# A change to a kernel

A Trainium2 kernel in raw Bass. Each change is traced through the code before it is run; then its result is given, and at the end why.

## The inputs

From the reference program:

~~~python
D_MODEL = 1024
BATCH = 1
SEQ = 256
DEPTH = 2
D_FF = 2816
A_HEADS = 8
A_KV_HEADS = 2
A_HEAD_DIM = 64
WINDOW = 128
A_BLOCK = 128
B_HEADS = 4
B_KEY_DIM = 128
B_VAL_DIM = 128
B_CHUNK = 64
C_HEADS = 16
C_Q_RANK = 256
C_KV_RANK = 256
C_NOPE = 64
C_ROPE = 32
C_V = 64
C_QBLOCK = 128
ROPE_THETA = 10000.0
LN_EPS = 1e-5
RMS_EPS = 1e-6
DEEPNORM_ALPHA = (2 * DEPTH) ** 0.25
DEEPNORM_BETA = (8 * DEPTH) ** -0.25
N_EVEN = (DEPTH + 1) // 2
N_ODD = DEPTH // 2
N_SUB = 3
A_Q_W = A_HEADS * A_HEAD_DIM
A_KV_W = A_KV_HEADS * A_HEAD_DIM
B_K_W = B_HEADS * B_KEY_DIM
B_V_W = B_HEADS * B_VAL_DIM
HYB_SPLITS = (A_Q_W, A_KV_W, A_KV_W, B_K_W, B_K_W, B_K_W, B_V_W, B_V_W)
HYB_IN = sum(HYB_SPLITS)
HYB_OUT = A_Q_W + B_V_W
MLA_DOWN = C_Q_RANK + C_KV_RANK + C_ROPE
F32 = jnp.float32
kernel_name = 'hybrid_swa_hgrn2_mla_macaron_deepnorm_adaln'
_drawn_inputs = setup_inputs
def setup_inputs(seed: int = 0) -> dict:
    key = jax.random.key(seed)
    ks = jax.random.split(key, 24)
    nrm = lambda k, shape, s: jax.random.normal(k, shape, F32) * s
    d = D_MODEL
    return {
        'x': nrm(ks[0], (BATCH, SEQ, d), 1.0),
        'c': nrm(ks[1], (BATCH, d), 1.0),
        'positions': jnp.broadcast_to(jnp.arange(SEQ, dtype=jnp.int32), (BATCH, SEQ)),
        'ada_w': nrm(ks[2], (DEPTH, d, N_SUB * 3 * d), 0.1 * d ** -0.5),
        'ada_b': nrm(ks[3], (DEPTH, N_SUB * 3 * d), 0.01),
        'ln_g': 1.0 + nrm(ks[4], (DEPTH, N_SUB, d), 0.01),
        'ln_b': nrm(ks[5], (DEPTH, N_SUB, d), 0.01),
        'ffn_w_gate': nrm(ks[6], (DEPTH, 2, d, D_FF), d ** -0.5),
        'ffn_w_up': nrm(ks[7], (DEPTH, 2, d, D_FF), d ** -0.5),
        'ffn_w_down': nrm(ks[8], (DEPTH, 2, D_FF, d), DEEPNORM_BETA * D_FF ** -0.5),
        'hyb_w_in': nrm(ks[9], (N_EVEN, d, HYB_IN), d ** -0.5),
        'hyb_w_out': nrm(ks[10], (N_EVEN, HYB_OUT, d), DEEPNORM_BETA * HYB_OUT ** -0.5),
        'attn_sink': nrm(ks[11], (N_EVEN, A_HEADS), 0.5),
        'hgrn_lb_logits': nrm(ks[12], (DEPTH + 1, B_K_W), 0.1),
        'hgrn_norm_w': 1.0 + nrm(ks[13], (N_EVEN, B_HEADS, B_VAL_DIM), 0.01),
        'mla_w_down': nrm(ks[14], (N_ODD, d, MLA_DOWN), d ** -0.5),
        'mla_q_norm': 1.0 + nrm(ks[15], (N_ODD, C_Q_RANK), 0.01),
        'mla_kv_norm': 1.0 + nrm(ks[16], (N_ODD, C_KV_RANK), 0.01),
        'mla_w_uq': nrm(ks[17], (N_ODD, C_Q_RANK, C_HEADS * (C_NOPE + C_ROPE)), C_Q_RANK ** -0.5),
        'mla_w_ukv': nrm(ks[18], (N_ODD, C_KV_RANK, C_HEADS * (C_NOPE + C_V)), C_KV_RANK ** -0.5),
        'mla_w_out': nrm(ks[19], (N_ODD, C_HEADS * C_V, d), DEEPNORM_BETA * (C_HEADS * C_V) ** -0.5),
    }
def setup_inputs(seed=0):
    import zlib
    import numpy as np
    out = dict(_drawn_inputs(seed))
    spreads = {}
    factors = {'ada_b': 6.899,
     'attn_sink': 8.0,
     'hgrn_lb_logits': 8.0,
     'hgrn_norm_w': 8.0,
     'mla_q_norm': 8.0,
     'mla_kv_norm': 8.0}
    for name, (base, spread) in spreads.items():
        noise = np.random.default_rng([zlib.crc32(name.encode()), seed]).standard_normal(out[name].shape)
        drawn = base * np.exp(spread * noise) if base else spread * noise
        out[name] = jnp.asarray(drawn.astype(out[name].dtype))
    for name, factor in factors.items():
        out[name] = (out[name] * factor).astype(out[name].dtype)
    return out
~~~

## The kernel

This version passes the check below. Parts that the changes do not touch are left out, as marked.

~~~python
import math
from contextlib import ExitStack
import numpy as np
import concourse.bass as bass
from concourse import mybir
F32 = mybir.dt.float32
F32R = mybir.dt.float32r
I32 = mybir.dt.int32
ALU = mybir.AluOpType
ACT = mybir.ActivationFunctionType
AX = mybir.AxisListType
P = 128
D = 1024
SEQ = 256
DFF = 2816
KD = D // P
NT = SEQ // P
# ... lines 18 to 25 left out
RING = 6
RAW = 3
SLOT = 2048
# ... lines 29 to 31 left out
def build(nc, A, out):
# ... lines 33 to 40 left out
    with ExitStack() as ctx:
        def sb(name, shape, dt=F32):
            return ctx.enter_context(nc.sbuf_tensor(name, shape, dt))
        def sem(name):
            return ctx.enter_context(nc.semaphore(name))
        w_raw = sb("w_raw", [P, RAW, SLOT])
        w_hi = sb("w_hi", [P, RING, SLOT], F32R)
        w_lo = sb("w_lo", [P, RING, SLOT], F32R)
        x = sb("x", [P, NT, D])
        hT_hi = sb("hT_hi", [P, KD, SEQ], F32R)
        hT_lo = sb("hT_lo", [P, KD, SEQ], F32R)
        gate_row = sb("gate_row", [P, D])
        spare_row = sb("spare_row", [P, D])
        c_row = sb("c_row", [P, D])
# ... lines 55 to 73 left out
        ada_raw = [arena[:, n:n + D] for n in (0, 1024, 2048, 4096, 5120, 6144)]
# ... lines 75 to 122 left out
        m_o = sb("m_o", [P, NT, D])
# ... lines 124 to 136 left out
        gate_dram = nc.dram_tensor("gate_scratch", (6, D), F32, kind="Internal").ap()
# ... lines 138 to 141 left out
        raw_full = [sem(f"raw_full{i}") for i in range(RAW)]
        hi_ready = sem("hi_ready")
        lo_ready = [sem(f"lo_ready{i}") for i in range(RING)]
        slot_free = [sem(f"slot_free{i}") for i in range(RING)]
        ada_full = [sem(f"ada_full{i}") for i in range(ADA_RING)]
        piece_done = sem("piece_done")
        consts_in = sem("consts_in")
        cond_in = sem("cond_in")
        cond_spread = sem("cond_spread")
# ... lines 151 to 156 stand in the diff
        head_f = sem("head_f")
        head_hi = sem("head_hi")
        head_h = sem("head_h")
        head_full = [sem(f"head_full{a}") for a in range(HEAD)]
# ... lines 161 to 166 stand in the diff
        mods_ready = sem("mods_ready")
        gate_ready = sem("gate_ready")
        gu_done = sem("gu_done")
        silu_done = sem("silu_done")
        hid_ready = sem("hid_ready")
        hid_tr = sem("hid_tr")
# ... lines 173 to 241 left out
        STAGE_PIECES = {0: (HEAD, 64), 2: (64, 100), 3: (100, 136), 5: (136, 144)}
# ... lines 243 to 249 left out
        def pieces_done(n):
            return n - sum(a < n for a in COLUMN)
        COLUMN = (1,)
        head_raw = [arena[:, n:n + D] for n in (7168, 8192, 9216)] + [gate_row[:, :]]
        head_raw += [m_o[:, h, :] for h in range(2)] + ada_raw
        head_raw += head_raw[0:4]
# ... lines 256 to 261 stand in the diff
            if s == 0 and i < BACK:
                return (Y[0][0], Y[0][1], Y[1][0], Y[1][1], G[0], G[1])[i]
            return G[i % 2]
        def up_slot(s, c, k):
            if s == 0 and c < 3:
                return c + 3 * (k // 4)
# ... lines 268 to 280 left out
            c, t = UNITS[i]
            if i < 17:
                return [] if t else [3 * (c + 1) + 1] if i else [3, 4]
            return {17: [30, 31], 18: [32], 19: [33]}.get(i, [])
        def pieces_of(s):
            if s not in STAGE_PIECES:
# ... lines 287 to 293 stand in the diff
            else:
                counts = [0 if i in (10, 17) else 4 if i == 11 else 2 for i in range(1, 20)]
            n = {}
            for i, count in enumerate(counts):
                n[1 + i] = range(a, a + count)
                a += count
# ... lines 300 to 307 left out
        FREES = {("proj", 3): 0, ("kT", 0): 2, ("proj", 6): 4, ("proj", 8): 6, ("A", 0): 8, ("A", 2): 10, ("A", 6): 12}
        def hybrid_plan():
# ... lines 310 to 313 left out
            yield from (("A", 0), ("M", 0), ("hi", 11), ("ln", 1), ("Y", 2), ("proj", 10), ("Z", 2), ("A", 1), ("O", 0),
                        ("M", 1), ("Y", 3), ("lo", 11), ("Z", 3), ("hi", 12), ("proj", 11), ("A", 2), ("O", 1), ("M", 2),
                        ("Y", 4))
            yield from attention_step(0, 8)
            yield from (("lo", 12), ("A", 3), ("O", 2), ("M", 3), ("Z", 4), ("Y", 5), ("hi", 13), ("proj", 12))
            yield from attention_step(1, 8)
            yield from (("O", 3), ("Z", 5), ("A", 4), ("M", 4), ("Y", 6))
            yield from attention_step(2, 8)
            yield from (("lo", 13), ("A", 5), ("O", 4), ("M", 5), ("Y", 7), ("hi", 14))
            yield from attention_step(3, 8)
            yield from (("Z", 6), ("Z", 7), ("proj", 13), ("hg", 0), ("hg", 1), ("A", 6), ("O", 5), ("M", 6))
            yield from attention_step(4, 8)
            yield from (("lo", 14), ("A", 7), ("O", 6), ("M", 7), ("hi", 15))
# ... lines 327 to 382 left out
        def mla_width(n):
            if n in (1, 2):
                return (7 * M_CQ, M_CQ)[n - 1]
            return (768, 1024)[(n + 1) % 2] if 3 <= n < MOUT else SLOT
# ... lines 387 to 389 left out
        def slot_size(j):
# ... lines 391 to 393 left out
            return SLOT
# ... lines 395 to 420 left out
        def entry_count(quarters, s, t):
            return (s - 1) * (len(quarters[0]) + len(quarters[1])) + t * len(quarters[0])
        def turned(k):
            n = k // 4 * 2 + k % 2
            return slice(n * P, (n + 1) * P)
        block = ctx.enter_context(nc.Block())
# ... lines 427 to 439 stand in the diff
                if a < HEAD:
                    if a >= 12:
                        piece_used(a - 12)
                    sp.dma_start(head_raw[a], A["ada_w"][s, n]).then_inc(head_full[a], 16)
                    return
                piece_used(a - ADA_RING if a - ADA_RING >= HEAD else 6 + a % ADA_RING)
                sp.dma_start(ada_raw[a % ADA_RING], A["ada_w"][s, n]).then_inc(ada_full[a % ADA_RING], 16)
            def piece_used(a):
                if a in COLUMN:
                    sp.wait_ge(piece_col, COLUMN.index(a) + 1)
                else:
                    sp.wait_ge(piece_done, pieces_done(a + 1))
            def first_half(q, c):
                j, h = 3 * (q // 2) + c, q % 2
                if j >= RAW and h == 0:
                    sp.wait_ge(lo_half, j - RAW + 1)
                elif j >= RAW:
# ... lines 457 to 467 stand in the diff
                    first, end = STAGE_PIECES[s]
                    ahead = 2 if s == last_sub else ADA_RING
                    def behind_lo(n):
                        if base[s] + n + RAW < ALL_SLOTS:
                            load(base[s] + n + RAW)
                    def behind_piece(a):
# ... lines 474 to 488 stand in the diff
                        behind_piece(first + 4)
                    else:
                        if s != 3:
                            sp.wait_ge(n_ready, 2 * s)
                        for a in range(first, min(first + ahead, end)):
                            ada_piece(a)
                    pieces = pieces_of(s)
                    for i in range(BACK if s == 0 else 0, 20):
                        if i == 18:
                            behind_lo(31)
# ... lines 499 to 501 left out
                        for n in mid_slots(i):
                            behind_lo(n)
                        if i == 0:
                            behind_lo(2)
                        for n in end_slots(i):
                            if n != 31:
                                behind_lo(n)
                        for a in todo[2:]:
                            behind_piece(a)
                    behind_lo(34)
                else:
                    if kind == "mla":
                        with nc.allow_non_contiguous_dma(reason="few words"):
                            for v, w in enumerate((A["mla_q_norm"], A["mla_kv_norm"])):
                                sp.dma_start(norm_col[:, 2 * v:2 * v + 2], w[0].rearrange("(k p) -> p k", p=P))\
                                    .then_inc(mla_in, 16)
                    for j in range(base[s] + RAW + 2, base[s + 1] + RAW + 2):
                        load(j)
            sp.wait_ge(x_ready, 2 * last_sub + 1)
            sp.dma_start(out[0, 0:P, :], x[:, 0, :]).then_inc(out_done, 16)
            for half in range(2):
                c = slice(half * 512, half * 512 + 512)
                sp.wait_ge(x_ready, 2 * last_sub + 2 + half)
                sp.dma_start(out[0, P:2 * P, c], x[:, 1, c]).then_inc(out_done, 16)
            sp.wait_ge(out_done, 48)
        @block.gpsimd
        def _(pool):
# ... lines 529 to 532 left out
            def gate_load(s):
                if s > 0:
                    pool.wait_ge(n_ready, 2 * s)
                pool.wait_ge(gate_out, 16 * (s + 1))
                pool.dma_start(gate_row[:, :], gate_dram[s:s + 1, :].broadcast_to([P, D])).then_inc(gate_ready, 16)
            step(nc.gpsimd.memset(ident[:, :], 0.0))
            step.wait()
            nc.gpsimd.affine_select(out=ident[:, :], in_=ident[:, :], compare_op=ALU.not_equal, fill=1.0,
                                    base=0, pattern=[[-1, P]], channel_multiplier=1).then_inc(ident_ready, 1)
# ... lines 542 to 551 stand in the diff
                    if subs[s][0] == "hyb":
                        pool.wait_ge(o_ready, 4)
                    elif subs[s][0] == "mla":
                        pool.wait_ge(o_ready, O0 + 4)
                    if s > 0:
                        pool.wait_ge(x_ready, 2 * s)
                    for v, w in enumerate((A["ln_g"], A["ln_b"])):
                        pool.dma_start(ln_rows[:, v, :], w[l, sub:sub + 1, :].broadcast_to([P, D]))\
# ... lines 560 to 567 left out
            for s, (kind, _, _) in enumerate(subs):
# ... lines 569 to 574 left out
                if kind == "hyb":
# ... lines 576 to 578 left out
                    pool.dma_start(pos_row, A["positions"].broadcast_to([P, SEQ])).then_inc(mix_in, 16)
                    with nc.allow_non_contiguous_dma(reason="256 words"):
                        pool.dma_start(pos_col[:, :], A["positions"][0].rearrange("(t p) -> p t", p=P))\
                            .then_inc(mix_in, 16)
                    pool.dma_start(sink_cols[:, :], A["attn_sink"].broadcast_to([P, 8])).then_inc(mix_in, 16)
# ... lines 584 to 598 left out
                    for stage, m in hybrid_plan():
# ... lines 600 to 611 left out
                        elif stage == "hg" and m == 1:
                            pool.wait_ge(hA_done, 7)
                            pool.dma_start(norm_row, A["hgrn_norm_w"].rearrange("o h n -> o (h n)").broadcast_to([P, 512]))\
# ... lines 615 to 634 left out
                                                    neg_half[:, 0:1].broadcast_to([P, 2]), ALU.pow).then_inc(rms_ready, 1)
                ln_tail(s)
        @block.scalar
        def _(act):
            def split_hi(j0, parts=(0, 1)):
                if j0 >= ALL_SLOTS:
# ... lines 641 to 649 stand in the diff
                        act.wait_ge(proj_done, P0 + free_by_piece(old))
# ... lines 651 to 659 stand in the diff
                if t == 0:
                    act.wait_ge(mods_ready, s)
                act.wait_ge(h_ready, 4 * u)
                own, other = entry_count(ENTRY_ACT, s, t), entry_count(ENTRY_DVE, s, t)
                for q in range(4):
                    if q in ENTRY_ACT[t]:
# ... lines 666 to 676 left out
                    nc.scalar.activation(hT_hi[:, 2 * q:2 * q + 2, t * P:(t + 1) * P],
                                         scratch[:, q * 256:q * 256 + 256].rearrange("p (k n) -> p k n", k=2), ACT.Copy)\
                        .then_inc(h_hi_ready, 1)
            def attention_exp(m):
                act.wait_ge(s_max, m + 1)
                for a in range(2):
# ... lines 683 to 695 stand in the diff
                    act.wait_ge(raw_first[j], 16)
                else:
                    act.wait_ge(raw_full[j % RAW], 16 * (j // RAW + 1))
                part = slice(h * SLOT // 2, (h + 1) * SLOT // 2)
# ... lines 700 to 705 stand in the diff
                else:
                    act.wait_ge(n_tr, 4)
                for t in range(NT):
                    area, n = (scratch, scratch2)[t], 2 * q + t + 1
                    for k in (2 * q, 2 * q + 1):
                        op = nc.scalar.activation(area[:, k * P:(k + 1) * P], first_block(t, k), ACT.Identity,
                                                  bias=mod_B[:, 0, k:k + 1], scale=mod_G[:, 0, k:k + 1])
                    op.then_inc(head_f, 1)
                    act.wait_ge(head_f, n)
                    op = nc.scalar.activation(hT_hi[:, 2 * q:2 * q + 2, t * P:(t + 1) * P],
                                              area[:, 2 * q * P:(2 * q + 2) * P].rearrange("p (k n) -> p k n", k=2), ACT.Copy)
                    if q < 3:
# ... lines 718 to 724 stand in the diff
                    def silu(i):
                        act.wait_ge(gu_done, ffn_units[s] + i + 1)
                        if s == 0 and 2 <= i < BACK:
                            act.wait_ge(hid_ready, i - 1)
                        nc.scalar.activation(sg[:, i % 2, :], unit_bank(s, i)[:, 0:CW], ACT.Silu).then_inc(silu_done, 1)
                    def take_hi(i):
# ... lines 731 to 743 stand in the diff
                            silu(i)
                            take_hi(i - 1)
                            split_hi(5 + i)
                        take_hi(5)
                        split_hi(11)
                    for i in range(BACK if s == 0 else 0, LAST + 1):
                        silu(i)
                        if i == 0:
                            enter(s, 1)
                        for n in mid_slots(i):
                            split_hi(base[s] + n)
                        if i == 20:
                            split_hi(base[s] + 34)
                        take_hi(i)
                        for n in end_slots(i):
                            split_hi(base[s] + n)
                if kind == "mla":
                    for stage, m in mla_plan():
                        if stage == "enter":
                            enter(s, 1)
                        elif stage in ("split", "hi"):
                            split_hi(base[s] + m[0], m[1:])
# ... lines 766 to 771 left out
                        elif stage in ("kv_out", "cq_out"):
# ... lines 773 to 776 left out
                            nc.scalar.activation(c_nat[:, t, M_FIRST[v]:M_FIRST[v] + width], bank[:, 0:width], ACT.Copy)                                .then_inc(c_out, 1)
                            nc.scalar.activation(bank[:, 256:512] if v else cq_square[t], bank[:, 0:256], ACT.Square,
                                                 accum_out=ssq[:, 2 * t + v:2 * t + v + 1]).then_inc(proj_read, 1)
                        elif stage == "cn":
# ... lines 781 to 784 left out
                            for n in range(2):
                                k = 2 * v + n
                                op = nc.scalar.activation(hT_hi[:, k, t * P:(t + 1) * P], c_bank(t, v)[:, n * P:(n + 1) * P],
                                                          ACT.Copy, scale=norm_col[:, k:k + 1])
                            op.then_inc(c_hi, 1)
                        elif stage == "uq":
# ... lines 791 to 796 left out
                            nc.scalar.activation(q_nat[:, t, :, :], mla_bank(stage, m)[:, 0:384].rearrange("p (h n) -> p h n", h=4),
                                                 ACT.Copy, scale=rms[:, 2 * t:2 * t + 1]).then_inc(proj_read, 1)
                        elif stage == "ukv":
# ... lines 800 to 807 left out
                            nc.scalar.activation(k_nat[:, t, :, 0:64], kv[:, :, 0:64], ACT.Copy, scale=own)
                            nc.scalar.activation(v_nat[g][:, t, :].rearrange("p (h n) -> p h n", h=4), kv[:, :, 64:128],
                                                 ACT.Copy, scale=own).then_inc(proj_read, 1)
# ... lines 811 to 821 left out
                        elif stage == "V":
# ... lines 823 to 825 left out
                            for a in range(2):
                                h = 4 * g + 2 * p + a
                                op = nc.scalar.activation(m_o[:, t, h * 64:h * 64 + 64], banks[5][:, a * 64:a * 64 + 64],
                                                          ACT.Copy, scale=rden[:, m % 4, a:a + 1])
                            op.then_inc(o_att, 1)
                        elif stage == "owin":
# ... lines 832 to 835 left out
                            nc.scalar.activation(hT_hi[:, 4 * half:4 * half + 4, t * P:(t + 1) * P],
                                                 banks[6 + t][:, :].rearrange("p (k n) -> p k n", k=4), ACT.Copy)\
                                .then_inc(o_hi, 1)
                if kind == "hyb":
                    for stage, m in hybrid_plan():
# ... lines 841 to 843 left out
                        elif stage in ("split", "hi"):
                            split_hi(base[s] + m)
# ... lines 846 to 851 left out
                        elif stage == "proj" and m < 13:
# ... lines 853 to 856 left out
                            if g == 0:
                                kk = bank[:, 0:128].rearrange("p (g n) -> p g n", g=2)
                                for c in range(2):
                                    nc.scalar.activation(k_dup[:, t, :, c * 64:c * 64 + 64], kk, ACT.Copy)
                                op = nc.scalar.activation(va[:, t, :], bank[:, 128:256], ACT.Copy)
                            elif g == 1:
                                op = nc.scalar.activation(hv[:, t, :], bank[:, :], ACT.Copy)
# ... lines 864 to 867 left out
                            elif g == 5:
                                op = nc.scalar.activation(qT[:, 2 * t:2 * t + 2, :], pair, ACT.Copy, scale=0.125)
                            else:
                                op = nc.scalar.activation(hg_gate[0], bank[:, :], ACT.Copy)
# ... lines 872 to 898 left out
                        elif stage == "P":
# ... lines 900 to 902 left out
                            nc.scalar.activation(win_pT[:, m % 2, :], banks[4][:, :], ACT.Copy).then_inc(pT_ready, 1)
                        elif stage == "V":
# ... lines 905 to 907 left out
                            for a in range(2):
                                h = 2 * p + a
                                op = nc.scalar.activation(o_win[:, t, h * 64:h * 64 + 64],
                                                          banks[1][:, a * 64:a * 64 + 64], ACT.Copy,
# ... lines 912 to 916 left out
                        elif stage == "hT":
                            act.wait_ge(o_tr, m + 2)
                            nc.scalar.activation(hT_hi[:, 4:8, m * P:(m + 1) * P],
                                                 banks[6 + m][:, :].rearrange("p (k n) -> p k n", k=4), ACT.Copy)\
                                .then_inc(o_hi, 1)
                        elif stage == "owin":
                            act.wait_ge(o_tr, OWIN[m] + 1)
                            nc.scalar.activation(hT_hi[:, 0:4, m * P:(m + 1) * P],
                                                 banks[(5, 2)[m]][:, :].rearrange("p (k n) -> p k n", k=4), ACT.Copy)\
                                .then_inc(o_hi, 1)
                if s < last_sub:
                    enter(s + 1, 0)
                    split_hi(base[s + 1] + 2)
        @block.vector
        def _(dve):
            step = Count(dve, dve_step)
            def split_lo(j0, parts=(0, 1)):
                if j0 >= ALL_SLOTS:
                    return
# ... lines 936 to 942 stand in the diff
            def ada_piece(a):
                if a < HEAD:
                    dve.wait_ge(head_full[a], 16)
                else:
                    dve.wait_ge(ada_full[a % ADA_RING], 16 * ((a - HEAD) // ADA_RING + 1))
                raw = head_raw[a] if a < HEAD else ada_raw[a % ADA_RING]
                nc.vector.scalar_tensor_tensor(out=raw, in0=raw, scalar=1.0, in1=c_row[:, :], op0=ALU.mult, op1=ALU.mult,
                                               accum_out=mod_col[:, a:a + 1]).then_inc(piece_done, 1)
                s, n = divmod(a, PIECES)
                if s > 0 and n == HEAD - 1:
                    mods(s)
                if n == PIECES - 1:
                    gate_cols(s)
# ... lines 956 to 991 left out
                added(s, 1)
                norm(s, 1, None if early else lambda: entry_lo(s + 1, 0, 3))
            def of_pieces(tile, s, first, count, each=1):
                return tile[:, s * PIECES + first:s * PIECES + first + (count - 1) * each + 1:each]
            ada_bias = cols[:, 108:252]
            def mods_of_first(q):
# ... lines 998 to 1003 stand in the diff
                    nc.vector.scalar_tensor_tensor(out=mod_G[:, 0, 1:2], in0=of_pieces(mod_col, 0, 3, 1), scalar=1.0,
                                                   in1=of_pieces(ada_bias, 0, 3, 1), op0=ALU.add, op1=ALU.add)
                else:
                    nc.vector.scalar_tensor_tensor(out=mod_G[:, 0, j], in0=of_pieces(mod_col, 0, 4 * q + 1, 2, 2), scalar=1.0,
                                                   in1=of_pieces(ada_bias, 0, 4 * q + 1, 2, 2), op0=ALU.add, op1=ALU.add)
                nc.vector.tensor_tensor(mod_B[:, 0, j], of_pieces(mod_col, 0, 4 * q, 2, 2),
                                        of_pieces(ada_bias, 0, 4 * q, 2, 2), ALU.add).then_inc(first_mods, 1)
            def split_lo_half(q, c):
                j, h = 3 * (q // 2) + c, q % 2
                dve.wait_ge((hi_half, hi_ready)[h], j + 1)
                part = slice(h * SLOT // 2, (h + 1) * SLOT // 2)
                nc.vector.tensor_tensor(w_lo[:, j, part], w_raw[:, j % RAW, part], w_hi[:, j, part].bitcast(F32), ALU.subtract)\
                    .then_inc((lo_half, lo_ready[j])[h], 1)
# ... lines 1017 to 1365 left out
                        t, half = m
                        out_lo(O0 + 2 * half + t, 4 * half, banks[6 + t], t)
            def out_lo(n, k0, bank, t):
                dve.wait_ge(o_hi, n + 1)
                hi = hT_hi[:, k0:k0 + 4, t * P:(t + 1) * P]
                nc.vector.tensor_tensor(hT_lo[:, k0:k0 + 4, t * P:(t + 1) * P],
# ... lines 1372 to 1378 stand in the diff
                mods_of_first(q)
                split_lo_half(q, 0)
                for t in range(NT):
                    area = (scratch, scratch2)[t]
                    if q < 3:
                        dve.wait_ge(head_hi, 2 * q + t + 1)
                    else:
                        dve.wait_ge(h_hi_ready, 4 * t + 4)
                    op = nc.vector.tensor_tensor(hT_lo[:, 2 * q:2 * q + 2, t * P:(t + 1) * P],
                                                 area[:, 2 * q * P:(2 * q + 2) * P].rearrange("p (k n) -> p k n", k=2),
                                                 hT_hi[:, 2 * q:2 * q + 2, t * P:(t + 1) * P].bitcast(F32), ALU.subtract)
                    if q < 3:
# ... lines 1391 to 1398 stand in the diff
                    def hidden(i):
                        dve.wait_ge(silu_done, ffn_units[s] + i + 1)
                        if s == 0 and 2 <= i < BACK:
                            dve.wait_ge(hid_tr, i - 1)
                        nc.vector.tensor_tensor(hid[:, i % 2, :], sg[:, i % 2, :], unit_bank(s, i)[:, CW:2 * CW], ALU.mult)\
                            .then_inc(hid_ready, 1)
                    def take_lo(i):
                        dve.wait_ge(fT_hi_ready, ffn_units[s] + i + 1)
                        nc.vector.tensor_tensor(fT_lo[:, i % 2, :], T[i % 2][:, 0:CW], fT_hi[:, i % 2, :].bitcast(F32),
                                                ALU.subtract).then_inc(fT_ready, 1)
# ... lines 1409 to 1415 stand in the diff
                        take_lo(0)
# ... lines 1417 to 1422 stand in the diff
                        for i in (4, 5):
                            hidden(i)
                            take_lo(i - 1)
                            split_lo(5 + i)
                            ada_piece(first + i - 2)
                        take_lo(5)
                        split_lo(11)
                        ada_piece(first + 4)
                    for i in range(BACK if s == 0 else 0, 20):
# ... lines 1432 to 1438 left out
                        for a in todo[:2]:
                            ada_piece(a)
# ... lines 1441 to 1450 left out
                        for a in todo[2:]:
                            ada_piece(a)
# ... lines 1453 to 1478 left out
        def _(pe):
# ... lines 1480 to 1492 left out
            def slot_wait(j0):
                pe.wait_ge(lo_ready[j0 % RING], j0 // RING + 1)
            def freed(j0):
                return slot_free[j0 % RING]
            def owed(s):
                return freed(base[s] - 1) if s > 0 else None
            def out_project(s, i, t, slots, rows, inputs, qs=(0, 1)):
# ... lines 1500 to 1505 left out
                def part(q, half):
                    k, w = 2 * rows[i] + q, slice(q * D + half * 512, q * D + half * 512 + 512)
                    tok = slice(t * P, (t + 1) * P)
                    return product(out_banks(s, t)[half][:, :], hT_hi[:, k, tok], hT_lo[:, k, tok], w_hi[:, j0 % RING, w],
                                   w_lo[:, j0 % RING, w], i == 0 and q == 0, i == 3 and q == 1)
# ... lines 1511 to 1525 left out
            def mla(s):
                for stage, m in mla_plan():
# ... lines 1528 to 1531 left out
                    elif stage in ("kv", "cq"):
# ... lines 1533 to 1535 left out
                        for k in range(KD):
# ... lines 1537 to 1545 left out
                            mm = product(bank[:, 0:width], hT_hi[:, k, tok], hT_lo[:, k, tok],
                                         w_hi[:, j0 % RING, w], w_lo[:, j0 % RING, w], k == 0, k == KD - 1,
                                         owed(s) if (stage, t, k) == ("kv", 0, 0) else None)
                        mm.then_inc(proj_done, 1)
                    elif stage in M_SLOT:
# ... lines 1551 to 1564 left out
                        for k in range(2):
                            w, tok = slice(k * width, (k + 1) * width), slice(t * P, (t + 1) * P)
                            mm = product(bank[:, 0:width], hT_hi[:, 2 * v + k, tok], hT_lo[:, 2 * v + k, tok],
                                         w_hi[:, j0 % RING, w], w_lo[:, j0 % RING, w], k == 0, k == 1)
# ... lines 1569 to 1625 left out
                    elif stage == "owin":
# ... lines 1627 to 1632 left out
                        for k in range(4):
                            c = (4 * half + k) * P
                            mm = nc.tensor.transpose(banks[6 + t][:, k * P:(k + 1) * P], m_o[:, t, c:c + P], ident[:, :])
# ... lines 1636 to 1643 left out
            def hybrid(s):
                for stage, m in hybrid_plan():
# ... lines 1646 to 1648 left out
                    b = m % 2 if stage in ("A", "O", "S", "P") else None
# ... lines 1650 to 1653 left out
                    elif stage == "proj":
                        g, t = PIECE[m]
                        width = HG[g][1]
                        per = SLOT // width
# ... lines 1658 to 1660 left out
                        if g in HG_T:
                            for h in range(2):
                                for k in range(KD):
# ... lines 1664 to 1667 left out
                                    mm = product(bank[:, h * SEQ:(h + 1) * SEQ], w_hi[:, j0 % RING, w], w_lo[:, j0 % RING, w],
# ... lines 1669 to 1672 left out
                        else:
                            for k in range(KD):
# ... lines 1675 to 1681 left out
                                mm = product(bank[:, 0:width], hT_hi[:, k, tok], hT_lo[:, k, tok], w_hi[:, j0 % RING, w],
                                             w_lo[:, j0 % RING, w], k == 0, k == KD - 1, frees if k == 0 else None)
# ... lines 1684 to 1695 left out
                    elif stage == "A":
# ... lines 1697 to 1701 left out
                        first, second = slice(0, 64), slice(64, 128)
# ... lines 1703 to 1709 left out
                        if m < 4:
                            block_of(first, slice(64, 128), kend[0], qdec[1])
                            block_of(first, slice(256, 384), kend[0], q_far[b][:, 0:128])
                            block_of(second, slice(256, 320), kend[1], qdec[2])
                            block_of(second, slice(320, 384), kend[1], q_far[b][:, 128:192])
                            mm = block_of(first, slice(192, 256), kend[2], qdec[3])
                        else:
                            block_of(second, slice(128, 192), kend[3], qdec[2])
                            block_of(second, slice(256, 384), kend[3], q_far[b][:, 64:192])
                            block_of(first, slice(320, 384), kend[2], qdec[1])
                            block_of(first, slice(256, 320), kend[2], q_far[b][:, 0:64])
# ... lines 1721 to 1781 left out
                        mm.then_inc(o_tr, 1)
                    elif stage == "out":
                        i, t, *q = m
                        if m == (0, 0):
                            pe.wait_ge(proj_read, 14)
                        out_project(s, i, t, HOUT, range(4), {0: OWIN[t] + 1, 2: t + 2}, q or (0, 1))
# ... lines 1788 to 1795 stand in the diff
                    mm.then_inc(head_tr, 1)
                else:
                    mm.then_inc(n_tr, 2)
            def column():
                pe.wait_ge(cond_col, 1)
                pe.wait_ge(head_full[1], 16)
# ... lines 1802 to 1805 left out
            def up_quarter(q, i, frees=None):
# ... lines 1807 to 1813 left out
                if t == 0:
                    if q % 2 == 0:
                        pe.wait_ge(lo_half, j0 + 1)
                    else:
                        slot_wait(j0)
                for k in (2 * q, 2 * q + 1):
                    w = slice((k % 4) * 512, (k % 4 + 1) * 512)
                    tok = slice(t * P, (t + 1) * P)
                    mm = product(unit_bank(0, i)[:, :], hT_hi[:, k, tok], hT_lo[:, k, tok], w_hi[:, j0, w], w_lo[:, j0, w],
# ... lines 1823 to 1836 left out
            for s, (kind, _, _) in enumerate(subs):
                if kind == "ffn":
                    def up(i):
                        c, t = UNITS[i]
                        for k in range(KD):
# ... lines 1842 to 1851 left out
                            mm = product(G[i % 2][:, :], hT_hi[:, k, tok], hT_lo[:, k, tok],
                                         w_hi[:, j0 % RING, w], w_lo[:, j0 % RING, w], k == 0, k == KD - 1,
# ... lines 1854 to 1863 left out
                    def down(i, halves=(0, 1), frees=None):
# ... lines 1865 to 1870 left out
                        for half in halves:
                            for q in range(2):
                                w = slice(q * D + half * 512, q * D + half * 512 + 512)
                                mm = product(Y[t][half][:, :], fT_hi[:, i % 2, q * P:(q + 1) * P],
                                             fT_lo[:, i % 2, q * P:(q + 1) * P], w_hi[:, j0 % RING, w],
                                             w_lo[:, j0 % RING, w], c == 0 and q == 0, c == NCH - 1 and q == 1,
# ... lines 1877 to 1922 left out
def _laid_out(inputs):
    n = DEPTH * N_SUB
    def pieces(a):
        a = a.reshape(n, 3, D, -1)
# ... lines 1927 to 1930 left out
    def ffn(l, half, ahead=0):
        gate, up, down = (np.asarray(inputs[f"ffn_w_{k}"])[l, half] for k in ("gate", "up", "down"))
        chunks = []
        for c in range(0, DFF, CW):
            both = np.concatenate([gate[:, c:c + CW], up[:, c:c + CW]], axis=1)
            chunks.append((tiles(both[:D // 2]), tiles(both[D // 2:]), tiles(down[c:c + CW])))
# ... lines 1937 to 1940 left out
    def columns(a, c, width):
        rows = SLOT // width * P
        return (tiles(a[r:r + rows, c:c + width]) for r in range(0, a.shape[0], rows))
    def hybrid():
        for c, width in ((512, 256), (2304, 512), (768, 512), (1280, 512), (1792, 512), (0, 512), (2816, 512)):
            yield from columns(np.asarray(inputs["hyb_w_in"])[0], c, width)
        yield from columns(np.asarray(inputs["hyb_w_out"])[0], 0, D)
    def latent():
# ... lines 1949 to 1956 left out
        yield from columns(np.asarray(inputs["mla_w_out"])[0], 0, D)
    slots = [*ffn(0, 0, 3), *hybrid(), *ffn(0, 1), *ffn(1, 0), *latent(), *ffn(1, 1)]
    packed = np.zeros((len(slots), P, SLOT), np.float32)
    for j, slot in enumerate(slots):
        packed[j, :, :slot.shape[1]] = slot
    w = np.asarray(inputs["ada_w"]).reshape(DEPTH, D, N_SUB * 3, D).transpose(0, 2, 3, 1)
# ... lines 1963 to 1966 left out
    ada[0, 1] = ada[0, 1].reshape(P, KD, P).transpose(2, 1, 0).reshape(P, D)
    return {**inputs, "ada_w": ada, "w": packed, "cols": np.concatenate(rows).T}
def kernel(**inputs):
# ... lines 1970 to 1980 left out
    out = nc.dram_tensor("out_0_dram", (1, SEQ, D), F32, kind="ExternalOutput").ap()
# ... lines 1982 to 1984 left out
~~~

## The check

Each version is built for the chip and then run in the instruction-level simulator with its race detector on. The run must end, and the outputs must be finite and agree with the reference within bounds. A version can fail by a data race, a semaphore race, a deadlock, NaN or inf, wrong values, a read of memory that it has not written, or a refusal by the build. The simulator fills memory that was never written with NaN and refuses most reads of bytes that still belong to an earlier tile.

## Change 1, to the kernel above

~~~diff
--- before.py
+++ after.py
@@ -151,6 +151,7 @@
         cond_col = sem("cond_col")
         piece_col = sem("piece_col")
         raw_first = [sem(f"raw_first{j}") for j in range(6)]
+        raw_apart = sem("raw_apart")
         hi_half = sem("hi_half")
         lo_half = sem("lo_half")
         head_tr = sem("head_tr")
@@ -161,6 +162,7 @@
         gate_col_ready = sem("gate_col_ready")
         gate_out = sem("gate_out")
         x_in = [sem(f"x_in{t}") for t in range(NT)]
+        x_rest = [sem(f"x_rest{t}") for t in range(NT)]
         ident_ready = sem("ident_ready")
         cond_ready = sem("cond_ready")
         first_mods = sem("first_mods")
@@ -256,6 +258,9 @@
         def first_block(t, k):
             n = (2 * t + k % 2) * P
             return T[1][:, n:n + P]
+        APART = 6
+        def raw_of(j):
+            return m_o.rearrange("p t n -> p (t n)") if j == APART else w_raw[:, j % RAW, :]
         def units_of(s):
             return FIRST_UNITS if s == 0 else UNITS
         def unit_bank(s, i):
@@ -287,7 +292,7 @@
                 return {}
             a, end = STAGE_PIECES[s]
             if s == 0:
-                counts = [0, 0, 0, 0, 0] + [3] * 9 + [4] + [3] * 4
+                counts = [0, 0, 0, 0, 0] + [3, 4] * 5 + [3, 1, 2, 2]
                 a += 5
             elif s == 5:
                 counts = [1] * KD
@@ -427,13 +432,15 @@
         @block.sync
         def _(sp):
             def load(j):
-                if j >= RAW:
+                if j == APART + RAW:
+                    sp.wait_ge(lo_ready[APART - RAW], 1)
+                elif j >= RAW:
                     sp.wait_ge(lo_ready[(j - RAW) % RING], (j - RAW) // RING + 1)
                 n = slot_size(j) // 2
                 for h in range(2):
                     load_half(j, h, n, raw_full[j % RAW])
             def load_half(j, h, n, full):
-                sp.dma_start(w_raw[:, j % RAW, h * n:h * n + n], A["w"][j, :, h * n:h * n + n]).then_inc(full, 16)
+                sp.dma_start(raw_of(j)[:, h * n:h * n + n], A["w"][j, :, h * n:h * n + n]).then_inc(full, 16)
             sp.dma_start(spare_row[0:1, :], A["c"]).then_inc(cond_in, 16)
             def ada_piece(a):
                 s, n = divmod(a, PIECES)
@@ -457,11 +464,17 @@
                     sp.wait_ge(lo_ready[j - RAW], 1)
                 load_half(j, h, SLOT // 2, (raw_first[j], raw_full[j % RAW])[h])
             for q in range(4):
-                for n in (1, 0, 2) if q == 0 else (0, 1, 2):
-                    ada_piece(4 * q + n)
-                first_half(q, 0)
-                ada_piece(4 * q + 3)
-                first_half(q, 1)
+                if q == 0:
+                    for n in (1, 0, 2, 3):
+                        ada_piece(n)
+                    first_half(0, 0)
+                    first_half(0, 1)
+                else:
+                    for n in range(3):
+                        ada_piece(4 * q + n)
+                    first_half(q, 0)
+                    first_half(q, 1)
+                    ada_piece(4 * q + 3)
                 first_half(q, 2)
             for s, (kind, l, half) in enumerate(subs):
                 if kind == "ffn":
@@ -474,15 +487,20 @@
                         if a + ahead < end:
                             ada_piece(a + ahead)
                     if s == 0:
-                        ada_piece(first)
-                        ada_piece(first + 1)
-                        for c in range(3):
-                            load(6 + c)
-                            ada_piece(first + 2 + c)
-                        ada_piece(first + 5)
+                        piece_used(5)
+                        for h in range(2):
+                            load_half(APART, h, SLOT // 2, raw_apart)
+                        for j in (7, 8):
+                            sp.wait_ge(lo_half, j - 2)
+                            load_half(j, 0, SLOT // 2, raw_full[j % RAW])
+                        for j in (7, 8):
+                            sp.wait_ge(lo_ready[j - RAW], 1)
+                            load_half(j, 1, SLOT // 2, raw_full[j % RAW])
+                        for n in range(3):
+                            ada_piece(first + 2 * n)
+                            ada_piece(first + 2 * n + 1)
+                            load(9 + n)
                         behind_piece(first)
-                        for n in (6, 7, 8):
-                            behind_lo(n)
                         for n in range(3):
                             behind_piece(first + 1 + n)
                             behind_lo(9 + n)
@@ -542,10 +560,12 @@
             nc.gpsimd.memset(neg_half[:, :], -0.5).then_inc(ident_ready, 1)
             nc.gpsimd.memset(scratch[0:1, 0:P], 1.0).then_inc(ident_ready, 1)
             pool.dma_start(cols[:, :], A["cols"]).then_inc(consts_in, 16)
-            pool.dma_start(x[:, 1, :], A["x"][0, P:2 * P, :]).then_inc(x_in[1], 16)
+            pool.dma_start(x[:, 1, 0:2 * P], A["x"][0, P:2 * P, 0:2 * P]).then_inc(x_in[1], 16)
             for n in range(16):
                 op = nc.gpsimd.memset(freq[:, n:n + 1], float(np.float32(10000.0) ** np.float32(-n / 16)))
             op.then_inc(freq_ready, 1)
+            pool.wait_ge(cond_ready, 1)
+            pool.dma_start(x[:, 1, 2 * P:D], A["x"][0, P:2 * P, 2 * P:D]).then_inc(x_rest[1], 16)
             def ln_tail(s):
                 def rows():
                     l, sub = divmod(s, N_SUB)
@@ -641,9 +661,12 @@
                     return
                 n = slot_size(j0)
                 if parts == (1,):
-                    nc.scalar.activation(w_hi[:, j0 % RING, n // 2:n], w_raw[:, j0 % RAW, n // 2:n], ACT.Copy).then_inc(hi_ready, 1)
+                    nc.scalar.activation(w_hi[:, j0 % RING, n // 2:n], raw_of(j0)[:, n // 2:n], ACT.Copy).then_inc(hi_ready, 1)
                     return
-                act.wait_ge(raw_full[j0 % RAW], 32 * (j0 // RAW))
+                if j0 == APART:
+                    act.wait_ge(raw_apart, 32)
+                else:
+                    act.wait_ge(raw_full[j0 % RAW], 32 * (j0 // RAW - (j0 % RAW == APART % RAW)))
                 if j0 >= RING:
                     old = j0 - RING
                     if free_by_piece(old):
@@ -651,9 +674,9 @@
                     else:
                         act.wait_ge(slot_free[old % RING], sum(not free_by_piece(j) for j in range(old % RING, old + 1, RING)))
                 if parts == (0,):
-                    nc.scalar.activation(w_hi[:, j0 % RING, 0:n // 2], w_raw[:, j0 % RAW, 0:n // 2], ACT.Copy)
+                    nc.scalar.activation(w_hi[:, j0 % RING, 0:n // 2], raw_of(j0)[:, 0:n // 2], ACT.Copy)
                     return
-                nc.scalar.activation(w_hi[:, j0 % RING, 0:n], w_raw[:, j0 % RAW, 0:n], ACT.Copy).then_inc(hi_ready, 1)
+                nc.scalar.activation(w_hi[:, j0 % RING, 0:n], raw_of(j0)[:, 0:n], ACT.Copy).then_inc(hi_ready, 1)
             def enter(s, t):
                 u = 2 * s + t
                 act.wait_ge(n_tr, 2 * u + 1)
@@ -683,13 +706,14 @@
                     op = nc.scalar.activation(win_s[:, m % 2, a, :], win_s[:, m % 2, a, :], ACT.Exp,
                                               bias=neg_max[:, m % 2, a:a + 1], accum_out=den[:, m % 4, a:a + 1])
                 op.then_inc(s_exp, 1)
-            act.dma_start(x[:, 0, :], A["x"][0, 0:P, :]).then_inc(x_in[0], 16)
+            act.dma_start(x[:, 0, 0:2 * P], A["x"][0, 0:P, 0:2 * P]).then_inc(x_in[0], 16)
             act.wait_ge(cond_spread, 1)
             for half in range(2):
                 op = nc.scalar.activation(c_row[:, half * 512:half * 512 + 512], G[half][:, :], ACT.Silu)
             op.then_inc(cond_ready, 1)
             act.wait_ge(consts_in, 16)
             nc.scalar.activation(cond[:, :], cond[:, :], ACT.Silu).then_inc(cond_col, 1)
+            act.dma_start(x[:, 0, 2 * P:D], A["x"][0, 0:P, 2 * P:D]).then_inc(x_rest[0], 16)
             def split_hi_half(q, c):
                 j, h = 3 * (q // 2) + c, q % 2
                 if h == 0:
@@ -700,6 +724,8 @@
                 nc.scalar.activation(w_hi[:, j, part], w_raw[:, j % RAW, part], ACT.Copy).then_inc((hi_half, hi_ready)[h], 1)
             for q in range(4):
                 split_hi_half(q, 0)
+                if q > 0:
+                    split_hi_half(q, 1)
                 act.wait_ge(first_mods, q + 1)
                 if q < 3:
                     act.wait_ge(head_tr, 2 * q + 2)
@@ -718,7 +744,8 @@
                         op.then_inc(head_hi, 1)
                     else:
                         op.then_inc(h_hi_ready, 4)
-                split_hi_half(q, 1)
+                    if q == 0 and t == 0:
+                        split_hi_half(q, 1)
                 split_hi_half(q, 2)
             for s, (kind, _, _) in enumerate(subs):
                 if kind == "ffn":
@@ -731,13 +758,14 @@
                         act.wait_ge(hid_tr, ffn_units[s] + i + 1)
                         nc.scalar.activation(fT_hi[:, i % 2, :], T[i % 2][:, 0:CW], ACT.Copy).then_inc(fT_hi_ready, 1)
                     if s == 0:
-                        for i in range(2):
-                            silu(i)
-                            split_hi(6 + i)
+                        split_hi(6)
+                        silu(0)
+                        silu(1)
+                        split_hi(7)
+                        split_hi(8)
                         take_hi(0)
                         silu(2)
                         take_hi(1)
-                        split_hi(8)
                         silu(3)
                         take_hi(2)
                         for i in (4, 5):
@@ -936,7 +964,7 @@
                 dve.wait_ge(hi_ready, j0 + 1)
                 n = slot_size(j0)
                 c = slice(parts[0] * n // 2, (parts[-1] + 1) * n // 2)
-                op = nc.vector.tensor_tensor(w_lo[:, j0 % RING, c], w_raw[:, j0 % RAW, c], w_hi[:, j0 % RING, c].bitcast(F32),
+                op = nc.vector.tensor_tensor(w_lo[:, j0 % RING, c], raw_of(j0)[:, c], w_hi[:, j0 % RING, c].bitcast(F32),
                                              ALU.subtract)
                 if parts[-1] == 1:
                     op.then_inc(lo_ready[j0 % RING], 1)
@@ -998,6 +1026,7 @@
                 j = slice(2 * q, 2 * q + 2)
                 dve.wait_ge(piece_done, pieces_done(4 * q + 4))
                 if q == 0:
+                    dve.wait_ge(consts_in, 16)
                     dve.wait_ge(piece_col, 1)
                     nc.vector.scalar_tensor_tensor(out=mod_G[:, 0, 0:1], in0=T[0][:, 0:1], scalar=1.0,
                                                    in1=of_pieces(ada_bias, 0, 1, 1), op0=ALU.add, op1=ALU.add)
@@ -1372,7 +1401,6 @@
                                         bank[:, :].rearrange("p (k n) -> p k n", k=4), hi.bitcast(F32),
                                         ALU.subtract).then_inc(o_ready, 1)
             dve.wait_ge(cond_ready, 1)
-            dve.wait_ge(consts_in, 16)
             for q in range(4):
                 for a in (0, 2, 3) if q == 0 else range(4 * q, 4 * q + 4):
                     ada_piece(a)
@@ -1391,8 +1419,7 @@
                         op.then_inc(head_h, 1)
                     else:
                         op.then_inc(h_ready, 4)
-                split_lo_half(q, 1)
-                split_lo_half(q, 2)
+                    split_lo_half(q, 1 + t)
             for s, (kind, _, _) in enumerate(subs):
                 if kind == "ffn":
                     pieces = pieces_of(s)
@@ -1409,7 +1436,6 @@
                     if s == 0:
                         first = STAGE_PIECES[0][0]
                         hidden(0)
-                        ada_piece(first)
                         split_lo(6)
                         hidden(1)
                         split_lo(7)
@@ -1417,6 +1443,7 @@
                         hidden(2)
                         take_lo(1)
                         split_lo(8)
+                        ada_piece(first)
                         hidden(3)
                         take_lo(2)
                         ada_piece(first + 1)
@@ -1788,8 +1815,10 @@
             def enter_first(q, t):
                 if q == 0:
                     pe.wait_ge(x_in[t], 16)
-                elif t == 0:
-                    pe.wait_ge(head_f, 2 * q)
+                else:
+                    pe.wait_ge(x_rest[t], 16)
+                    if t == 0:
+                        pe.wait_ge(head_f, 2 * q)
                 for k in (2 * q, 2 * q + 1):
                     mm = nc.tensor.transpose(first_block(t, k), x[:, t, k * P:(k + 1) * P], ident[:, :])
                 if q < 3:
~~~

### Trace

**1. The diff, hunk by hunk.**
- New semaphores `raw_apart` and `x_rest[t]`.
- `raw_of(j)`: slot 6 (`APART`) stages in `m_o` ([P, 2·1024], as wide as SLOT 2048). Every other slot stages in `w_raw[:, j % 3]`.
- `pieces_of(0)`: the counts change.
- `load`: slot 9 waits on `lo_ready[3]`. `load_half` writes through `raw_of`.
- SP head loop: some half loads move relative to the ada pieces.
- SP stage 0: slot 6 goes on `raw_apart`, slots 7 and 8 load as separate halves, and pieces 16 to 21 interleave with slots 9 to 11.
- Pool and ACT: `x` loads in two parts.
- ACT `split_hi`: the `raw_full` count changes and `raw_apart` is added. The order of the half splits and of stage 0 changes.
- DVE: `raw_of` in `split_lo`, a later `consts_in` wait, and `split_lo_half(q, 1 + t)`. `ada_piece(first)` moves.
- PE `enter_first`: waits on `x_rest`.

**2. m_o as staging for slot 6.** `head_raw` entries 4 and 5 are `m_o[:, 0]` and `m_o[:, 1]`, so ada pieces 4 and 5 live there first. Does the slot 6 DMA overwrite an unread piece? `piece_used(5)` waits `piece_done >= pieces_done(6)` = 6 − 1 = 5. DVE's order is 0, 2, 3, 4, 5, so the fifth increment is piece 5. The reuse is covered. Both halves then increment only `raw_apart`, and ACT waits 32, the sum of the two. DVE's lo split follows `hi_ready >= 7`. Printed later writers of `m_o` belong to the MLA stage.

**3. Slot 9 and the new counts.** `w_raw[0]` now passes from slot 3 to slot 9, and `lo_ready[9 - 6 = 3] >= 1` is slot 3's complete lo split. `raw_full[0]` holds 16 (slot 0, second half) + 16 (slot 3, second half) + 32 (slot 9) = 64. ACT's formula gives 32·(3 − 1) = 64. Slot 12 expects 32·3 = 96 and gets it. For slot 7, `raw_full[1]` is 16 + 16 + 32 = 64 = 32·2, and slot 8 is alike. The final totals agree.

**4. Partial counts on raw_full[1].** The early halves deserve the same arithmetic at the moment of each wait. In the head, first halves of slots 0 to 5 go to `raw_first[j]` and second halves go to `raw_full[j % RAW]`. ACT's `split_hi_half(3, 1)` has j = 3·1 + 1 = 4 and h = 1, and waits `raw_full[1] >= 16 * (4 // 3 + 1)` = 32. The intended sources are slot 1's second half (16) and slot 4's second half (16).

The new SP code issues:

`sp.wait_ge(lo_half, j - 2)`
`load_half(j, 0, SLOT // 2, raw_full[j % RAW])`

For j = 7 that is `lo_half >= 5`, and the DMA adds 16 to the same `raw_full[1]`. Can this DMA be in flight before the ACT wait of 32 has passed on slot 4's own second half?

`lo_half` increments in `split_lo_half` only for h = 0: slots 0, 1, 2 in q = 0 and slots 3, 4, 5 in q = 2. Its fifth increment is slot 4's first half, in q = 2. Slot 4's second half is not handled until q = 3. So `lo_half >= 5` says nothing about the second half having landed.

**5. Does another wait close it?** SP's order at q = 3 is pieces 12, 13, 14, `first_half(3, 0)`, `first_half(3, 1)`, piece 15, `first_half(3, 2)`, `piece_used(5)`, slot 6's halves, `lo_half >= 5`, slot 7's first half. The waits on that path are:
- `piece_used(0..3)`;
- `lo_ready[0]`, `[1]`, `[2]` >= 1, which are about slots 0 to 2;
- `piece_done >= 5`;
- `lo_half >= 5`.

None depends on slot 4's second-half DMA, issued by SP in `first_half(3, 1)`. The Trainium skill, on DMA engines, states that DMAs from one issuing engine do not complete in FIFO order, and that two DMAs in flight on one semaphore can fill each other's count. Hence 16 + part of slot 4's second half + part of slot 7's first half can reach 32. ACT then reads `w_raw[:, 1, 1024:2048]` while slot 4's data may be missing.

**6. The same for slot 8.** `lo_half >= 6` is slot 5's first half in q = 2. `raw_full[2]` has slot 2 (16), then slot 5's second half and slot 8's first half both in flight, against ACT's wait of 32 for j = 5, h = 1. In the removed code, `load(7)` waited `lo_ready[4] >= 1`, which follows slot 4's second half being split. That ordering went with the removed `load(6 + c)` loop. The later `lo_ready[j - RAW]` wait guards only the second halves of 7 and 8. The bytes themselves do not overlap: slot 7's first half writes 0:1024, whose reader finished under `lo_half`.

**7. Pieces and order of ada.** Counts: 5 zeros, 35 from `[3, 4] * 5`, then 3 + 1 + 2 + 2 = 8. That makes 43, and 16 + 5 + 43 = 64. There are 19 entries, as before. SP's piece 16 waits for `piece_used(10)`, 17 for 11, 18 to 21 for 6 to 9. Those are head pieces, already consumed without SP's help. `load(10)` waits `lo_ready[1] >= 2`, which is slot 7, loaded earlier. No cycle appears.

**8. ACT and DVE half splits.** At q = 0, ACT does c = 0, the t = 0 entry, c = 1, the t = 1 entry, c = 2. DVE does c = 0, t = 0, c = 1, t = 1, c = 2, with matching counts on `hi_half`. At q > 0 ACT's c = 1 comes earlier, which relaxes DVE's wait for it. `split_hi(6)` before `silu(0)` needs slot 0 freed; the freeing lines for the first units are left out, so nothing is claimed about them.

**9. x and constants.** PE q = 0 reads columns 0:256, waiting `x_in[t]`. For q >= 1 it waits `x_rest[t]`, covering 256:1024. `consts_in` is now waited inside `mods_of_first(0)`, before the first printed read of `ada_bias`. `head_raw` and `c_row` do not need it.

**10. Weighing.** Staging in `m_o`, the final totals, the piece counts and the `x` halves hold. The fault is the shared `raw_full[1]` and `raw_full[2]`: ACT's wait of 32 can be met by increments from two unordered DMAs. The head kept first halves on `raw_first`, away from this count, and the new first halves do not. The missing order exists on every run, whatever the timing, and a semaphore race report is expected. Reading unlanded bytes would be its consequence.

Verdict before the run: it fails with a semaphore race (chance of passing: 12 in 100).

### Result

The version failed with a semaphore race.

~~~text
SemaphoreRace: SP (I-97) increments semaphore 101:raw_full1 from 32 to 48 and is not ordered after Activation (I-1068)'s wait for it >= 32, which can be met by SP (I-88) (incremented it to 32) and also by this update: on hardware the wait may pass after either.
~~~

## Trying a fix

Steps 4 and 5 found this fault, and step 6 its twin. I-88 is slot 4's second half (`raw_full1` to 32), I-97 slot 7's early first half (to 48), and I-1068 ACT's wait for slot 4. Slot 8 repeats it on `raw_full[2]`, so both need a separate count.

~~~diff
--- before.py
+++ after.py
@@ -493,5 +493,5 @@
                         for j in (7, 8):
                             sp.wait_ge(lo_half, j - 2)
-                            load_half(j, 0, SLOT // 2, raw_full[j % RAW])
+                            load_half(j, 0, SLOT // 2, raw_first[j - RAW])
                         for j in (7, 8):
                             sp.wait_ge(lo_ready[j - RAW], 1)
@@ -667,5 +667,7 @@
                     act.wait_ge(raw_apart, 32)
                 else:
-                    act.wait_ge(raw_full[j0 % RAW], 32 * (j0 // RAW - (j0 % RAW == APART % RAW)))
+                    if j0 in (7, 8):
+                        act.wait_ge(raw_first[j0 - RAW], 32)
+                    act.wait_ge(raw_full[j0 % RAW], 32 * (j0 // RAW) - (32 if j0 % RAW == APART % RAW else 16))
                 if j0 >= RING:
                     old = j0 - RING
~~~

`lo_half` 5 and 6 follow ACT's waits for 16 on `raw_first[4]` and `raw_first[5]`, so their reuse is ordered. The second halves still follow `lo_ready`. `raw_full[1]` and `raw_full[2]` reach 48 for slots 7 and 8 and 80 for 10 and 11; `raw_full[0]` stays at 64 for slot 9. The new risk is this arithmetic; left-out piece scheduling or `m_o` uses might hide a second fault, but the printed waits agree. Chance of passing: 82 in 100.

The patched version passed the check.

The pass confirms that no semaphore race, deadlock or wrong value is left in the simulator; the patched version was not run on a chip. The patch cures the fault on both counts, slot 8's included, though the run tested neither alone. The early first halves and the staging in `m_o` remain, and ACT gains a wait only on data that it reads.

## Why change 1 failed

The rule follows from the Trainium skill's DMA page, by which two DMAs in flight on one semaphore can fill each other's count: a semaphore count identifies a finished DMA only if no other DMA that the wait does not count can add to it before the wait has passed, unless that DMA comes after the increments that the wait counts. Before the change, `load(7)` and `load(8)` waited for `lo_ready[4]` and `lo_ready[5]`, which come after ACT's waits on the second halves of slots 4 and 5.

A chip would be exposed too, though not run: ACT could split slot 4's unlanded half.

The trace in hindsight. Steps 4 and 5 decided it, and they hold: the wait of 32, the fifth `lo_half` increment at q = 2, and no SP wait ahead of slot 7's first half that is tied to slot 4's second half. Step 6's twin on `raw_full[2]` is the same fault, though the message names only `raw_full1`.

The totals of step 3 (64, 64, 96) were right for the failing version; the patched version moves 16 of the increments for slots 7 and 8 elsewhere, so its counts there are 48. Step 8 left slot 0's freeing open because its lines are not printed. The patched version keeps `split_hi(6)` before `silu(0)` and passes, which settles that for the simulator.

To carry over. When a change issues a DMA earlier on a semaphore that already counts other loads, check, for every wait on that semaphore that does not count its increment but could be met by it, that the increment is ordered after the wait or after the increments that the wait counts. An order after the last reader of the bytes it overwrites is not enough.
